# A change to a kernel

A Trainium2 kernel in Tile for eight cores. Each change is traced through the code before it is run; then its result is given, and at the end why.

## The inputs

From the reference program:

~~~python
D_MODEL = 1024
BATCH = 1
SEQ = 2048
DEPTH = 1
GRID_W = 64
CTX_LEN = 256
N_MOD = 6
H_ATTN = 8
KV_ATTN = 2
HD_ATTN = 64
GQA_GROUP = H_ATTN // KV_ATTN
ATTN_WIDTH = H_ATTN * HD_ATTN
KV_WIDTH = KV_ATTN * HD_ATTN
ROPE_THETA = 10000.0
ROPE_PAIRS_AXIS = HD_ATTN // 4
Q_BLOCK = 128
H_GDN = 4
DK_GDN = 128
DV_GDN = 128
GDN_QK = H_GDN * DK_GDN
GDN_QKV_WIDTH = H_GDN * (2 * DK_GDN + DV_GDN)
GDN_WIDTH = H_GDN * DV_GDN
GDN_CHUNK = 64
SHORT_CONV = 3
MIX_WIDTH = ATTN_WIDTH + GDN_WIDTH
IN_SPLITS = (ATTN_WIDTH, KV_WIDTH, KV_WIDTH, GDN_QKV_WIDTH, GDN_WIDTH, H_GDN, H_GDN, H_GDN, H_GDN)
IN_WIDTH = ATTN_WIDTH + 2 * KV_WIDTH + GDN_QKV_WIDTH + GDN_WIDTH + 4 * H_GDN
D_FF = 2816
FFN_CONV = 3
EPS = 1e-6
kernel_name = "hymba_style_attn_gdn_dit_block"
_drawn_inputs = setup_float32
def setup_float32(seed: int = 0) -> dict:
    key = jax.random.key(0)
    ks = jax.random.split(key, 24)
    f32 = jnp.float32
    L = DEPTH
    def normal(k, shape, scale):
        return scale * jax.random.normal(k, shape, f32)
    def gain(k, shape):
        return 1.0 + 0.05 * jax.random.normal(k, shape, f32)
    a_log = jnp.log(jax.random.uniform(ks[12], (2, L, H_GDN), f32, 1.0, 16.0))
    dt = jnp.exp(jax.random.uniform(ks[13], (2, L, H_GDN), f32, float(np.log(1e-3)), float(np.log(1e-1))))
    dt_bias = dt + jnp.log(-jnp.expm1(-dt))
    return {
        "x": normal(ks[0], (BATCH, SEQ, D_MODEL), 1.0),
        "c": normal(ks[1], (BATCH, D_MODEL), 1.0),
        "ctx": normal(ks[2], (BATCH, CTX_LEN, D_MODEL), 1.0),
        "c_ctx": normal(ks[3], (D_MODEL,), 1.0),
        "w_mod": normal(ks[4], (L, D_MODEL, N_MOD * D_MODEL), 0.5 * D_MODEL ** -0.5),
        "b_mod": normal(ks[5], (L, N_MOD * D_MODEL), 0.02),
        "norm1_g": gain(ks[6], (L, D_MODEL)),
        "w_in": normal(ks[7], (L, D_MODEL, IN_WIDTH), D_MODEL ** -0.5),
        "q_norm_g": gain(ks[8], (L, HD_ATTN)),
        "k_norm_g": gain(ks[9], (L, HD_ATTN)),
        "attn_out_g": gain(ks[10], (L, ATTN_WIDTH)),
        "conv_qkv_w": normal(ks[11], (L, SHORT_CONV, GDN_QKV_WIDTH), SHORT_CONV ** -0.5),
        "a_log_f": a_log[0],
        "a_log_b": a_log[1],
        "dt_bias_f": dt_bias[0],
        "dt_bias_b": dt_bias[1],
        "gdn_norm_g": gain(ks[14], (L, DV_GDN)),
        "w_out": normal(ks[15], (L, MIX_WIDTH, D_MODEL), MIX_WIDTH ** -0.5),
        "norm2_g": gain(ks[16], (L, D_MODEL)),
        "w_up": normal(ks[17], (L, D_MODEL, 2 * D_FF), D_MODEL ** -0.5),
        "ffn_conv_w": normal(ks[18], (L, FFN_CONV, 2 * D_FF), FFN_CONV ** -0.5),
        "ffn_conv_b": normal(ks[19], (L, 2 * D_FF), 0.02),
        "w_down": normal(ks[20], (L, D_FF, D_MODEL), D_FF ** -0.5),
        "final_norm_g": gain(ks[21], (D_MODEL,)),
    }
def setup_float32(seed=0):
    import zlib
    import numpy as np
    out = dict(_drawn_inputs(seed))
    spreads = {}
    factors = {'ctx': 5.204,
     'norm1_g': 4.635,
     'q_norm_g': 8.0,
     'k_norm_g': 8.0,
     'attn_out_g': 25.66,
     'a_log_f': 3.335,
     'gdn_norm_g': 7.881,
     'norm2_g': 3.79,
     'ffn_conv_b': 8.0}
    for name, (base, spread) in spreads.items():
        noise = np.random.default_rng([zlib.crc32(name.encode()), seed]).standard_normal(out[name].shape)
        drawn = base * np.exp(spread * noise) if base else spread * noise
        out[name] = jnp.asarray(drawn.astype(out[name].dtype))
    for name, factor in factors.items():
        out[name] = (out[name] * factor).astype(out[name].dtype)
    return out
def setup_inputs():
    return {k: jnp.asarray(v).astype(jnp.bfloat16) for k, v in setup_float32(0).items()}
~~~

## The kernel

This version passes the check below. Parts that the changes do not touch are left out, as marked.

~~~python
import numpy as np
from concourse import mybir
import concourse.bass as bass
BF = mybir.dt.bfloat16
F16 = mybir.dt.float16
F32 = mybir.dt.float32
A = mybir.ActivationFunctionType
OP = mybir.AluOpType
X = mybir.AxisListType.X
GROUPS = [list(range(8))]
AXES = ("core_a", "core_b", "hbm")
EPS = 1e-6
NH = 258
NC_ = 292
def input_shard_spec():
    return {"w_mod": (None, None, AXES), "b_mod": (None, AXES)}
def _tables():
    t = np.arange(2048)
    row = (t // 64).astype(np.float32)
    col = (t % 64).astype(np.float32)
    inv = (10000.0 ** (-np.arange(16, dtype=np.float32) / 16)).astype(np.float32)
    ang = np.concatenate([row[:, None] * inv, col[:, None] * inv], -1).astype(np.float32)
    rope = np.concatenate([np.cos(ang), np.sin(ang)], -1).astype(np.float32)
    tri = np.zeros((8, 128, 11, 128), np.float32)
    hm = np.ones((8, 128, 4), np.float32)
# ... lines 26 to 45 left out
    return rope, tri.reshape(8, 128, 1408), hm, np.eye(128, dtype=np.float32)
def kernel(tc, ins, outs):
    nc = tc.nc
    V, S, T, G = nc.vector, nc.scalar, nc.tensor, nc.gpsimd
# ... lines 50 to 55 left out
    pid = nc.sync.partition_id()
    def exchange(parts, sync, kind="rearrange", pattern="R p S f -> S p R f"):
        with tc.collective(replica_groups=GROUPS, shared_outs=sync, sems=1) as cc:
            (recv,) = cc.sems
            inc = 0
            for dst, src in parts:
                inc += cc.remote_dma_broadcast_einops(dst, src, remote_sem=recv, **{kind: pattern})
            cc.wait_inc(recv, inc, acquire=sync)
    persist = tc.sbuf_pool(name="persist", bufs=1)
    P = persist.__enter__()
# ... lines 66 to 68 left out
    AP_ = a_cm.__enter__()
    ps_cm = tc.psum_pool(name="psp", bufs=2)
    PS = ps_cm.__enter__()
    W = AP_.tile([128, 8, 2832], BF, name="W")
    h = AP_.tile([128, 8, NC_], F16, name="h")
    NS = 416
    rg = AP_.tile([128, 8, NS], F32, name="rg")
    sg32 = AP_.tile([128, 8, NS], F32, name="sg32")
    sa = AP_.tile([64, 8, 544], F16, name="sa")
    sav = AP_.tile([128, 8, 196], BF, name="sav")
    e_cm = tc.sbuf_pool(name="epool", bufs=1, side="right")
    AE = e_cm.__enter__()
    wm = AE.tile([128, 8, 768], BF, name="wm")
    xt = AE.tile([128, 3, 1024], BF, name="xt")
    prow = AE.tile([84, 128], BF, name="prow")
    warm = P.tile([128, 1], F32, name="warm")
# ... lines 85 to 88 left out
    eye = P.tile([128, 128], F32, name="eye")
# ... lines 90 to 102 left out
    NPR = r
# ... lines 104 to 119 left out
    rp = C1.tile([128, 2, 64], F32, name="rp")
    nc.sync.dma_start(out=rp[:], in_=d_rope[bass.ds(pid * 256, 256), :].rearrange("(t p) c -> p t c", p=128))
    hm = P.tile([128, 4], F32, name="hm")
    nc.sync.dma_start(out=hm[:], in_=d_hm[bass.ds(pid, 1), :, :].rearrange("o p c -> p (o c)"))
    gqk_b = C1.tile([128, 2, 64], BF, name="gqk_b")
    nc.sync.dma_start(out=gqk_b[:, 0, :], in_=ins["q_norm_g"].broadcast_to([128, 64]))
    nc.sync.dma_start(out=gqk_b[:, 1, :], in_=ins["k_norm_g"].broadcast_to([128, 64]))
    abp_b = C1.tile([128, 16], BF, name="abp_b")
# ... lines 128 to 131 left out
    tri = C1.tile([128, 11, 128], F32, name="tri")
    nc.sync.dma_start(out=tri[:], in_=d_tri[bass.ds(pid, 1), :, :].rearrange("o p (a b) -> p (o a) b", a=11))
    fgb = P.tile([128, 1024], BF, name="fgb")
    nc.sync.dma_start(out=fgb[:], in_=ins["final_norm_g"][:].unsqueeze(0).broadcast_to([128, 1024]))
    eyeb = P.tile([128, 128], BF, name="eyeb")
    eyeh = P.tile([128, 128], F16, name="eyeh")
    V.tensor_copy(eyeb[:], eye[:])
    V.tensor_copy(eyeh[:], eye[:])
    mh = P.tile([128, 32], F32, name="mh")
    V.memset(mh[:], -0.5)
    epst = P.tile([128, 1], F32, name="epst")
    V.memset(epst[:], EPS)
    onesb = P.tile([128, 128], BF, name="onesb")
    V.memset(onesb[:], 1.0 / 1024)
    ones32 = P.tile([128, 128], F32, name="ones32")
    V.memset(ones32[:], 1.0)
    one1 = P.tile([128, 1], BF, name="one1")
    V.memset(one1[:], 1.0)
    pT_ps = PS.tile([128, 84], BF, name="pT_ps", tag="hs", bufs=1)
    T.transpose(pT_ps[:, 0:NPR], prow[0:NPR, :], eyeb[0:NPR, 0:NPR])
    pT = P.tile([128, 84], F32, name="pT")
    V.tensor_copy(pT[:, 0:NPR], pT_ps[:, 0:NPR])
    sc_ = AE.tile([128, 8, 2], F16, name="sc_")
    S.activation(sc_[:].rearrange("p k w -> p w k"), pT[:, 0:16].rearrange("p (w k) -> p w k", w=2), A.Silu)
    m_ps = PS.tile([128, 6, 2], F32, name="m_ps", tag="hs", bufs=1)
# ... lines 157 to 159 left out
    mine = P.tile([128, 6, 2], F32, name="mine")
    ob = offs["b_mod"]
    V.tensor_tensor(out=mine[:], in0=m_ps[:], in1=pT[:, ob:ob + 6].unsqueeze(2).broadcast_to([128, 6, 2]), op=OP.add)
    every = P.tile([128, 48, 2], F32, name="every")
    exchange([(every[:].rearrange("p (r b) w -> p r (b w)", r=8), mine[:].rearrange("p b w -> p (b w)"))], [every[:]],
             kind="repeat", pattern="R p f -> S p R f")
    ss = AE.tile([128, 3], F32, name="ss")
    sqj = AE.tile([128, 1024], BF, name="sqj")
    V.memset(ss[:], 1.0)
    nrow = [128, 128, 36]
    xh = AE.tile([128, 3, 1024], F16, name="xh")
    rs = AE.tile([128, 3], F32, name="rs")
# ... lines 172 to 174 left out
        V.tensor_scalar(out=rs[0:n, i:i + 1], in0=ss[0:n, i:i + 1], scalar1=1.0 / 1024, scalar2=EPS, op0=OP.mult, op1=OP.add)
        G.tensor_tensor(out=rs[0:n, i:i + 1], in0=rs[0:n, i:i + 1], in1=mh[0:n, 0:1], op=OP.pow)
        V.tensor_scalar(out=xh[0:n, i, :], in0=xt[0:n, i, :], scalar1=rs[0:n, i:i + 1], scalar2=None, op0=OP.mult)
    tps = []
    for k2 in range(4):
        tp = PS.tile([128, 2, NC_], F16, name="tp", tag="g", bufs=5)
# ... lines 181 to 188 left out
    xT = P.tile([128, 8, NH], BF, name="xT")
    with tc.high_priority(offset=-250):
        for k in range(8):
            tb = PS.tile([128, 260], BF, name="tb", tag="hm", bufs=1)
# ... lines 193 to 201 left out
    a1 = P.tile([128, 8, 2], F32, name="a1")
    n1 = offs["norm1_g"]
    V.tensor_scalar(out=a1[:], in0=every[:, 8:16, :], scalar1=1.0, scalar2=None, op0=OP.add)
    V.tensor_tensor(out=a1[:], in0=a1[:], in1=pT[:, n1:n1 + 8].unsqueeze(2).broadcast_to([128, 8, 2]), op=OP.mult)
# ... lines 206 to 215 left out
    AP_ = q_cm.__enter__()
    hc4 = AP_.tile([128, 8, 4, 32], F16, name="hc4")
    V.tensor_copy(hc4[:], h[:, :, 259:291].unsqueeze(2).broadcast_to([128, 8, 4, 32]))
    V.tensor_scalar(out=h[:, :, 0:259:258], in0=h[:, :, 0:259:258], scalar1=hm[:, 0:1], scalar2=None, op0=OP.mult)
    V.tensor_scalar(out=h[:, :, 257:292:34], in0=h[:, :, 257:292:34], scalar1=hm[:, 1:2], scalar2=None, op0=OP.mult)
    gqk = C1.tile([128, 2, 64], F32, name="gqk")
    G.tensor_scalar(out=gqk[:, 0, :], in0=gqk_b[:, 0, :], scalar1=0.125, scalar2=0.0, op0=OP.mult, op1=OP.add)
    G.tensor_copy(gqk[:, 1, :], gqk_b[:, 1, :])
    rt = C1.tile([128, 2, 2, 4, 32], F32, name="rt")
# ... lines 225 to 230 left out
    ge = AP_.tile([128, 3, 3, 8], F32, name="ge")
    araw = AP_.tile([128, 3, 8], F32, name="araw")
    V.tensor_copy(ge[:, :, 2, :], abp_b[:, 0:8].unsqueeze(1).broadcast_to([128, 3, 8]))
    def project(t):
# ... lines 235 to 238 left out
        if lat:
            q_ps = PS.tile([128, 8, 64], F32, name="q_ps", tag="g", bufs=5)
            for k in range(8):
                T.matmul(q_ps[:].rearrange("p a b -> p (a b)"), lh(k), W[:, k, 0:512], start=(k == 0), stop=(k == 7))
        kv_ps = PS.tile([128, 272], F32, name="kv_ps", tag="g" if lat else "att_o", bufs=5 if lat else 1)
# ... lines 244 to 250 left out
    def finish(t, q_ps, kv_ps):
        lat = t < 2
        nt = 128 if lat else 32
        nq = 10 if lat else 2
        h0 = 10 - nq
        qk = AP_.tile([128, 10, 64], F32, name="qk", bufs=2)
        sq = AP_.tile([128, 10, 64], F32, name="sq", bufs=2)
# ... lines 258 to 261 left out
        if lat:
            S.activation(qk[:, 0:8, :], q_ps[:], A.Copy)
        S.activation(qk[:, 8:10, :], kps, A.Copy)
        st = AP_.tile([128, 10], F32, name="st", bufs=2)
        V.tensor_reduce(out=st[:, h0:10], in_=sq[:, h0:10], op=OP.add, axis=X)
        S.activation(st[:, h0:10], st[:, h0:10], A.Sqrt, bias=epst[:, 0:1], scale=1.0 / 64)
        V.reciprocal(st[:, h0:10], st[:, h0:10])
        qr = AP_.tile([128, 10, 64], F16, name="qr", bufs=2)
        stb = st[:, h0:10].unsqueeze(2).broadcast_to([128, nq, 64])
        if lat:
            m4 = AP_.tile([128, 4, 10, 32], F32, name="m4", bufs=2)
            rr = AP_.tile([128, 10, 64], F32, name="rr", bufs=2)
            for j, half in enumerate((0, 1, 1, 0)):
                eng = V if j < 3 else G
                for w, (ha, hb) in enumerate(((0, 8), (8, 10))):
                    eng.tensor_tensor(out=m4[:, j, ha:hb, :], in0=qk[:, ha:hb, 32 * half:32 * half + 32],
                                      in1=rt[:, t, w, j, :].unsqueeze(1).broadcast_to([128, hb - ha, 32]), op=OP.mult)
            V.tensor_tensor(out=rr[:, :, 0:32], in0=m4[:, 0], in1=m4[:, 1], op=OP.subtract)
            V.tensor_tensor(out=rr[:, :, 32:64], in0=m4[:, 2], in1=m4[:, 3], op=OP.add)
            V.tensor_tensor(out=qr[:], in0=rr[:], in1=stb, op=OP.mult)
        else:
            V.tensor_tensor(out=qk[:, 8:10, :], in0=qk[:, 8:10, :], in1=gqk[:, 1, :].unsqueeze(1).broadcast_to([128, 2, 64]), op=OP.mult)
            V.tensor_tensor(out=qr[:, 8:10, :], in0=qk[:, 8:10, :], in1=stb, op=OP.mult)
        if lat:
            tq = PS.tile([64, 8, 128], F16, name="tq", tag="g", bufs=5)
# ... lines 287 to 289 left out
        tk = PS.tile([64, 2, 128], F16, name="tk", tag="hm", bufs=1)
# ... lines 291 to 293 left out
        for g in range(2):
            S.activation(sa[:, 4 * g:4 * g + 4, ko:ko + nt], tk[:, g, 0:nt].unsqueeze(1).broadcast_to([64, 4, nt]), A.Copy)
    def gates_in(t, kv_ps):
        for g in range(2):
            vsrc = kv_ps[:, 128 + 64 * g:192 + 64 * g].unsqueeze(1).broadcast_to([128, 4, 64])
            vdst = savs[t][:, 4 * g:4 * g + 4, 0:64]
            if t < 2:
                S.activation(vdst, vsrc, A.Copy)
            else:
                S.activation(vdst, vsrc, A.Copy, scale=hm[:, 2:3])
        V.tensor_tensor(out=araw[:, t, :], in0=kv_ps[:, 256:264], in1=abp_b[:, 8:16], op=OP.add)
        V.tensor_scalar(out=ge[:, t, 1, :], in0=kv_ps[:, 264:272], scalar1=-1.0, scalar2=85.0, op0=OP.mult, op1=OP.min)
# ... lines 306 to 310 left out
    V.tensor_scalar(out=ge[:, :, 0, :], in0=araw[:], scalar1=-1.0, scalar2=None, op0=OP.mult)
    V.tensor_tensor(out=ge[:, :, 0, :], in0=araw[:], in1=ge[:, :, 0, :], op=OP.min)
    S.activation(ge[:], ge[:], A.Exp)
    S.activation(warm[:], ge[:, 0, 0, 0:1], A.Silu)
    ra = C1.tile([128, 8, 544], F16, name="ra")
    V.memset(ra[64:128], 0.0)
    V.memset(ra[64:65, :, 256:512], 64.0)
    rv = C1.tile([128, 8, 196], BF, name="rv")
# ... lines 319 to 321 left out
    nrm_ps = PS.tile([128, 3, 4, 2], F32, name="nrm_ps", tag="att_o", bufs=1)
    for c3 in (1, 0, 2):
        for hh in range(4):
            blk = 4 * c3 + hh
            u_ps = PS.tile([128, NC_], F32, name="u_ps", tag="g", bufs=5)
            for k in range(8):
                T.matmul(u_ps[:], W[:, k, 768 + 128 * blk:896 + 128 * blk], h[:, k, :], start=(k == 0), stop=(k == 7))
            tcv = AP_.tile([128, 290], F32, name="tcv", bufs=3)
            S.activation(tcv[:], u_ps[:, 1:291], A.Copy, scale=pT[:, cw + 12 + blk:cw + 13 + blk])
            V.scalar_tensor_tensor(out=tcv[:], in0=u_ps[:, 0:290], scalar=pT[:, cw + blk:cw + blk + 1], in1=tcv[:], op0=OP.mult, op1=OP.add)
            V.scalar_tensor_tensor(out=tcv[:], in0=u_ps[:, 2:292], scalar=pT[:, cw + 24 + blk:cw + 25 + blk], in1=tcv[:], op0=OP.mult, op1=OP.add)
            dl_ = sg[:, hh, 0:768].rearrange("p (t e) -> p t e", t=2)[:, :, 128 * c3:128 * c3 + 128]
            S.activation(dl_, tcv[:, 0:256].rearrange("p (t e) -> p t e", t=2), A.Silu)
            if c3:
                S.activation(sg[:, hh, 768 + 32 * (c3 - 1):800 + 32 * (c3 - 1)], tcv[:, 258:290], A.Silu)
            else:
                pass
        for t in range(2):
# ... lines 340 to 344 left out
        if c3 < 2:
            s4 = AP_.tile([128, 4, 3, 128], BF, name="s4")
# ... lines 347 to 349 left out
            if c3:
                v4 = sg[:, 0:4, 768:800].unsqueeze(2).broadcast_to([128, 4, 4, 32])
                V.tensor_tensor(out=s4[:, :, 2, :].rearrange("p h (a b) -> p h a b", a=4), in0=v4, in1=v4, op=OP.mult)
            for hh in range(4):
                for t in range(3 if c3 else 2):
                    T.matmul(nrm_ps[:, t, hh, 1 - c3:2 - c3], s4[:, hh, t, :], one1[:], start=True, stop=True)
                if c3 == 0:
                    T.matmul(nrm_ps[:, 2, hh, 1:2], s4[:, hh, 0, :], one1[:], start=True, stop=True)
    exchange([(rg[:], sg32[:])], [rg[:]])
    lnn = AP_.tile([128, 3, 16], F32, name="lnn")
    V.tensor_copy(lnn[:, 0, 0:4], sg[:, 0:4, 256:257].rearrange("p a b -> p (a b)"))
    V.tensor_scalar(out=lnn[:, :, 0:8], in0=ge[:, :, 0, :], scalar1=1.0, scalar2=None, op0=OP.add)
    V.tensor_scalar(out=lnn[:, :, 8:16], in0=nrm_ps[:].rearrange("p t h q -> p t (h q)"), scalar1=EPS, scalar2=None, op0=OP.add)
    S.activation(lnn[:], lnn[:], A.Ln)
    S.activation(warm[:], lnn[:, 0, 0:1], A.Exp)
    V.tensor_scalar(out=araw[:], in0=araw[:], scalar1=0.0, scalar2=None, op0=OP.max)
    gp = AP_.tile([128, 3, 8, 4], F32, name="gp")
    V.tensor_scalar(out=ge[:, :, 1, :], in0=ge[:, :, 1, :], scalar1=1.0, scalar2=None, op0=OP.add)
    V.reciprocal(gp[:, :, :, 1], ge[:, :, 1, :])
    V.tensor_tensor(out=araw[:], in0=araw[:], in1=lnn[:, :, 0:8], op=OP.add)
    V.scalar_tensor_tensor(out=gp[:, :, :, 0], in0=araw[:], scalar=-1.0, in1=ge[:, :, 2, :], op0=OP.mult, op1=OP.mult)
    for d in range(2):
        V.tensor_scalar(out=gp[:, :, 4 * d:4 * d + 4, 2:4], in0=lnn[:, :, 8:16].rearrange("p t (h q) -> p t h q", q=2), scalar1=-0.5, scalar2=None, op0=OP.mult)
    gx = C1.tile([128, 8, 12], F32, name="gx")
    gr = C1.tile([128, 8, 12], F32, name="gr")
    for t in range(2):
        V.tensor_copy(gx[:, 0:4, 4 * t:4 * t + 4], gp[:, t, 0:4])
        V.tensor_copy(gx[:, 4:8, 4 - 4 * t:8 - 4 * t], gp[:, t, 4:8])
    V.tensor_scalar(out=gx[:, :, 8:12], in0=gp[:, 2], scalar1=hm[:, 2:3], scalar2=None, op0=OP.mult)
    exchange([(gr[:], gx[:])], [gr[:]])
    dirv = pid // 4
    wk32 = C1.tile([128, 18, 192], F32, name="wk32")
    wk = wk32[:].bitcast(BF)
    rgf = rg[:].rearrange("p r e -> p (r e)")
    with nc.allow_non_contiguous_dma("chunk reorder"):
        for m in range(2):
            for kv in range(2):
# ... lines 387 to 391 left out
    kc = C1.tile([128, 256], F16, name="kc")
# ... lines 393 to 395 left out
    vc = C1.tile([128, 2, 65], BF, name="vc")
    V.memset(vc[:], 1.0)
    with nc.allow_low_precision("three of the four summands are exact zeros"):
        V.tensor_reduce(out=vc[:, :, 0:64], in_=rv[:, :, 130:194].rearrange("p (m i) e -> p m e i", m=2), op=OP.add, axis=X)
    def kblk(kb):
        if kb < 16:
            return ra[:, kb // 2, 256 + 128 * (kb % 2):384 + 128 * (kb % 2)]
        return kc[:, 128 * (kb - 16):128 * (kb - 15)]
    def vblk(kb):
        if kb < 16:
            return rv[:, kb // 2, 65 * (kb % 2):65 * (kb % 2) + 65]
        return vc[:, kb - 16, :]
    oat = C1.tile([128, 18, 64], BF, name="oat")
    V.memset(oat[:, 0:18:17, :], 0.0)
    marks = {}
    def max_units(qg):
        mc = C1.tile([128, 4], F16, name="mc", bufs=2)
        for qi in range(4):
            qt = 4 * qg + qi
            mp = C1.tile([128, 5], F32, name="mp", bufs=2)
            qap = ra[:, qt // 2, 128 * (qt % 2):128 * (qt % 2) + 128]
            for s in range(5):
                wd = 512 if s < 4 else 256
                m_ps2 = PS.tile([128, 512], F32, name="m_ps2", tag="hm", bufs=1)
                T.matmul(m_ps2[:, 0:wd], qap, ra[:, 2 * s:2 * s + 2, 256:512] if s < 4 else kc[:], start=True, stop=True)
                V.tensor_reduce(out=mp[:, s:s + 1], in_=m_ps2[:, 0:wd], op=OP.max, axis=X)
                if s == 4:
                    mx = C1.tile([128, 1], F32, name="mx", bufs=2)
                    V.tensor_reduce(out=mx[:], in_=mp[:], op=OP.max, axis=X)
                    V.tensor_scalar(out=mc[:, qi:qi + 1], in0=mx[:], scalar1=-1.0 / 64, scalar2=None, op0=OP.mult)
                yield "m"
        r_ps = PS.tile([128, 512], F32, name="r_ps", tag="hm", bufs=1)
        for qi in range(4):
            T.matmul(r_ps[64:65, 128 * qi:128 * qi + 128], mc[:, qi:qi + 1], eyeh[:], start=True, stop=True)
        V.tensor_copy(ra[64:65, 2 * qg:2 * qg + 2, 0:256], r_ps[64:65, :].rearrange("p (a b) -> p a b", a=2))
        yield "m"
    def exp_units(qg):
        o_ps2 = PS.tile([128, 4, 65], F32, name="o_ps2", tag="att_o", bufs=1)
        for kb in range(18):
            s_ps2 = PS.tile([128, 512], F32, name="s_ps2", tag="hs", bufs=1)
            T.matmul(s_ps2[:], kblk(kb), ra[:, 2 * qg:2 * qg + 2, 0:256], start=True, stop=True)
            pt = C1.tile([128, 512], BF, name="pt", bufs=4)
            S.activation(pt[:], s_ps2[:], A.Exp)
            for qi in range(4):
                T.matmul(o_ps2[:, qi, :], pt[:, 128 * qi:128 * qi + 128], vblk(kb), start=(kb == 0 and qi == 0), stop=(kb == 17 and qi == 3))
            if kb == 17:
                rec = C1.tile([128, 4], F32, name="rec", bufs=2)
                V.reciprocal(rec[:], o_ps2[:, :, 64])
                V.tensor_tensor(out=oat[:, 1 + 4 * qg:5 + 4 * qg, :], in0=o_ps2[:, :, 0:64], in1=rec[:].unsqueeze(2).broadcast_to([128, 4, 64]), op=OP.mult)
            yield "e"
    def units():
        yield from max_units(0)
        for qg in range(4):
            e = exp_units(qg)
            m = max_units(qg + 1) if qg < 3 else iter(())
            while True:
                a = next(m, None)
                if a:
                    yield a
                b = next(e, None)
                if b:
                    yield b
                if not a and not b:
                    break
    uq = units()
    def pump(n):
        for _ in range(n):
            if marks:
                with tc.issue_after(marks["gates"]), tc.issue_after(marks["ee"]):
                    next(uq, None)
            else:
                next(uq, None)
    pump(34)
    gv = C1.tile([128, 18, 4], F32, name="gv")
    gs = C1.tile([128, 2, 4], F32, name="gs")
    gd = C1.tile([128, 18, 4], F32, name="gd")
    V.tensor_reduce(out=gs[:], in_=gr[:, :, 8:12].rearrange("p (m i) e -> p m e i", m=2), op=OP.add, axis=X)
    gcp = C1.tile([128, 8, 8], F32, name="gcp")
    V.tensor_copy(gcp[:], gr[:, :, 0:8])
    V.tensor_tensor(out=gd[:, 0], in0=gs[:, 1], in1=gs[:, 0], op=OP.subtract)
    V.tensor_tensor(out=gd[:, 1], in0=gs[:, 0], in1=gs[:, 1], op=OP.subtract)
    for R in range(8):
        V.tensor_tensor(out=gd[:, 2 + 2 * R:4 + 2 * R].rearrange("p a b -> p (a b)"), in0=gcp[:, 7 - R], in1=gcp[:, R], op=OP.subtract)
    V.scalar_tensor_tensor(out=gv[:, 0:2], in0=gd[:, 0:2], scalar=hm[:, 3:4], in1=gs[:], op0=OP.mult, op1=OP.add)
    V.scalar_tensor_tensor(out=gv[:, 2:18].rearrange("p a b -> p (a b)"), in0=gd[:, 2:18].rearrange("p a b -> p (a b)"), scalar=hm[:, 3:4],
                           in1=gcp[:].rearrange("p a b -> p (a b)"), op0=OP.mult, op1=OP.add)
    zs = P.tile([128, 3, 4, 128], BF, name="zs")
    with tc.high_priority(offset=-1500):
        hz = AP_.tile([128, 8, 128], F16, name="hz")
# ... lines 485 to 487 left out
        for t in range(3):
            z_ps = PS.tile([128, 512], F32, name="z_ps", tag="g", bufs=5)
            for k in range(8):
                T.matmul(z_ps[:], h[:, k, 1 + 128 * t:129 + 128 * t] if t < 2 else hz[:, k, :], W[:, k, 2304:2816], start=(k == 0), stop=(k == 7))
            S.activation(zs[:, t].rearrange("p a b -> p (a b)"), z_ps[:], A.Copy)
    frow = AP_.tile([128, 2, 128], BF, name="frow")
    fw = ins["ffn_conv_w"][0].rearrange("j (n q) -> (j n) q", q=128)
# ... lines 495 to 497 left out
    fT = P.tile([128, 176], F32, name="fT")
    f_ps = PS.tile([128, 176], BF, name="f_ps", tag="g", bufs=5)
# ... lines 500 to 502 left out
    a2 = P.tile([128, 8], F32, name="a2")
    n2 = offs["norm2_g"]
    V.tensor_scalar(out=a2[:], in0=every[:, 32:40, 0], scalar1=1.0, scalar2=None, op0=OP.add)
    V.tensor_tensor(out=a2[:], in0=a2[:], in1=pT[:, n2:n2 + 8], op=OP.mult)
# ... lines 507 to 509 left out
    F = f_cm.__enter__()
    wupr = ins["w_up"][0].rearrange("(k p) (w n) -> p k w n", p=128, w=2)
    wog = F.tile([128, 4, 1024], BF, name="wog")
    woa = F.tile([128, 4, 1024], BF, name="woa")
# ... lines 514 to 517 left out
    agb = P.tile([128, 4], BF, name="agb")
    with nc.allow_non_contiguous_dma("tiny gain"):
        nc.sync.dma_start(out=agb[:], in_=ins["attn_out_g"][0].rearrange("(h p) -> p h", p=128))
    ag = P.tile([128, 4], F32, name="ag")
    G.tensor_copy(ag[:], agb[:])
    wups = []
    for c in range(11):
        wt = F.tile([128, 8, 2, 256], BF, name="wup", bufs=5)
        wups.append(wt)
        if c < 5:
            G.tensor_copy(wt[:, 0, :, 0:1], wk[:, 17, 0:1].unsqueeze(1).broadcast_to([128, 2, 1]))
        for w in range(2):
            nc.sync.dma_start(out=wt[:, :, w, :], in_=wupr[:, :, w, 256 * c:256 * c + 256])
    cpool_cm = tc.sbuf_pool(name="cpool", bufs=1, reuse_waits="tile")
    C = cpool_cm.__enter__()
    lvl = C.tile([128, 8, 128], BF, name="lvl")
    G.tensor_copy(lvl[:], tri[:, 3:11, :])
    mskb = C.tile([128, 4, 128], BF, name="mskb")
    for j in range(4):
        G.tensor_copy(mskb[:, j, :], tri[:, 1, :])
    strb = C.tile([128, 128], BF, name="strb")
    V.tensor_copy(strb[:], tri[:, 2, :])
    gc_ps = PS.tile([128, 64], F32, name="gc_ps", tag="g", bufs=5)
    gcol = C.tile([128, 18], F32, name="gcol")
    V.tensor_copy(gcol[:], gv[:, :, 0])
    T.matmul(gc_ps[:, 0:18], tri[:, 0, :], gcol[:], start=True, stop=True)
    T.matmul(gc_ps[:, 18:36], ones32[:], gcol[:], start=True, stop=True)
    gc = C.tile([128, 36], F32, name="gc")
    V.tensor_copy(gc[:], gc_ps[:, 0:36])
    gck = C.tile([128, 18], F32, name="gck")
    V.tensor_tensor(out=gck[:], in0=gc[:, 0:18], in1=gv[:, :, 2], op=OP.subtract)
    be = gv[:, :, 1]
    ee = C.tile([128, 6, 18], F32, name="ee")
    V.tensor_tensor(out=ee[:, 0], in0=gc[:, 0:18], in1=gv[:, :, 2], op=OP.add)
    V.tensor_tensor(out=ee[:, 1], in0=gc[:, 18:36], in1=gck[:], op=OP.subtract)
    V.tensor_copy(ee[:, 2], gc[:, 18:36])
    V.tensor_copy(ee[:, 3], gv[:, :, 2])
    V.tensor_tensor(out=ee[:, 4], in0=gc[:, 0:18], in1=gv[:, :, 3], op=OP.add)
    V.tensor_copy(ee[:, 5], gv[:, :, 3])
    marks["ee"] = S.activation(ee[:], ee[:], A.Exp).ins
    V.tensor_scalar(out=ee[:, 4:6], in0=ee[:, 4:6], scalar1=float(128 ** -0.5), scalar2=None, op0=OP.mult)
    V.tensor_tensor(out=ee[:, 0], in0=ee[:, 0], in1=be, op=OP.mult)
    marks["gates"] = V.tensor_tensor(out=ee[:, 3], in0=ee[:, 3], in1=be, op=OP.mult).ins
    beg, kd, dl, ber, eq, rq = (ee[:, j] for j in range(6))
    kbg = C.tile([128, 18, 128], BF, name="kbg")
    kdc = C.tile([128, 18, 128], BF, name="kdc")
    vb = C.tile([128, 18, 128], BF, name="vb")
    wT = C.tile([128, 18, 128], BF, name="wT")
    u = C.tile([128, 18, 128], BF, name="u")
    iT = C.tile([128, 16, 128], BF, name="iT")
    ogt = C.tile([128, 18, 128], BF, name="ogt")
    V.memset(ogt[:, 0:18:17, :], 0.0)
    ogf = ogt[:].rearrange("p a b -> p (a b)")
    Sf = C.tile([128, 128], F32, name="Sf")
    V.memset(Sf[:], 0.0)
    Sb0 = C.tile([128, 128], BF, name="Sb", bufs=3)
    V.memset(Sb0[:], 0.0)
    state = {"Sb": Sb0}
    def gtile(dt=F32, name="gps"):
        return PS.tile([128, 4, 128], dt, name=name, tag="g", bufs=5)
    Am = C.tile([128, 18, 128], BF, name="Am")
    At = C.tile([128, 18, 128], BF, name="At")
    Dm = C.tile([128, 18, 128], BF, name="Dm")
    XY0 = {}
    Rps = {}
    def decay_a(g0, gn):
        R_ps = gtile(name="R_ps")
        for j in range(gn):
            T.matmul(R_ps[:, j, :], gck[:, g0 + j:g0 + j + 1].broadcast_to([128, 128]), eye[:], start=(j == 0), stop=False)
        T.matmul(R_ps[:, 0:gn, :], eyeb[:], mskb[:, 0:gn, :], start=False, stop=True)
        for j in range(gn):
            S.activation(Dm[:, g0 + j, :], R_ps[:, j, :], A.Exp, scale=-1.0, bias=gc[:, g0 + j:g0 + j + 1])
    def decay_b(g0, gn):
        sl = slice(g0, g0 + gn)
        E = G if g0 >= 8 else V
        Ds = C.tile([128, 4, 128], BF, name="Ds", bufs=3)
        E.tensor_tensor(out=Ds[:, 0:gn, :], in0=Dm[:, sl, :], in1=strb[:].unsqueeze(1).broadcast_to([128, gn, 128]), op=OP.mult)
        kk_ps = gtile(name="kk_ps")
        for j in range(gn):
            T.matmul(kk_ps[:, j, :], wk[:, g0 + j, 128:256], wk[:, g0 + j, 128:256], start=True, stop=True)
        for j in range(gn):
            n = g0 + j
            V.scalar_tensor_tensor(out=Am[:, n, :], in0=kk_ps[:, j, :], scalar=ber[:, n:n + 1], in1=Ds[:, j, :], op0=OP.mult, op1=OP.mult)
        E.tensor_tensor(out=Am[:, sl, :], in0=Am[:, sl, :], in1=eyeb[:].unsqueeze(1).broadcast_to([128, gn, 128]), op=OP.add)
    def decay_c(g0, gn):
        sl = slice(g0, g0 + gn)
        E = G if g0 >= 8 else V
        at_ps = gtile(BF, "at_ps")
        for j in range(gn):
            T.transpose(at_ps[:, j, :], Am[:, g0 + j, :], eyeb[:])
        S.activation(At[:, sl, :], at_ps[:, 0:gn, :], A.Copy)
        XY = C.tile([128, 2, 4, 128], BF, name="XY", bufs=8)
        E.tensor_tensor(out=XY[:, 0, 0:gn, :], in0=Am[:, sl, :], in1=lvl[:, 0, :].unsqueeze(1).broadcast_to([128, gn, 128]), op=OP.mult)
        E.tensor_tensor(out=XY[:, 1, 0:gn, :], in0=At[:, sl, :], in1=lvl[:, 7, :].unsqueeze(1).broadcast_to([128, gn, 128]), op=OP.mult)
        return XY
    def level_a(g0, gn, lev, XY):
        b_ps = gtile(name="b_ps")
        for j in range(gn):
            T.matmul(b_ps[:, j, :], At[:, g0 + j, :], XY[:, 0, j, :], start=True, stop=True)
        Rm = C.tile([128, 4, 128], BF, name="Rm", bufs=3)
        V.tensor_tensor(out=Rm[:, 0:gn, :], in0=b_ps[:, 0:gn, :], in1=lvl[:, lev, :].unsqueeze(1).broadcast_to([128, gn, 128]), op=OP.mult)
        return Rm
    def level_b(g0, gn, lev, XY, Rm):
        XY2 = C.tile([128, 2, 4, 128], BF, name="XY", bufs=8)
        for w in range(1 if lev == 6 else 0, 2):
            xy_ps = gtile(name="xy_ps")
            for j in range(gn):
                if w:
                    T.matmul(xy_ps[:, j, :], Rm[:, j, :], XY[:, 1, j, :], start=True, stop=True)
                else:
                    T.matmul(xy_ps[:, j, :], XY[:, 1, j, :], Rm[:, j, :], start=True, stop=True)
            S.activation(XY2[:, w, 0:gn, :], xy_ps[:, 0:gn, :], A.Copy)
        return XY2
    def stage_out(g0, gn, XY):
        Y = XY[:, 1]
        lq = max(g0, 2)
        nq = g0 + gn - lq
        w_ps = gtile(name="w_ps")
        for j in range(gn):
            T.matmul(w_ps[:, j, :], kbg[:, g0 + j, :], Y[:, j, :], start=True, stop=True)
        S.activation(wT[:, g0:g0 + gn, :], w_ps[:, 0:gn, :], A.Copy)
        u_ps2 = gtile(name="u_ps2")
        for j in range(gn):
            T.matmul(u_ps2[:, j, :], Y[:, j, :], vb[:, g0 + j, :], start=True, stop=True)
        S.activation(u[:, g0:g0 + gn, :], u_ps2[:, 0:gn, :], A.Copy)
    def stage_kv(g0, gn):
        kt_ps = gtile(BF, "kt_ps")
        for j in range(gn):
            T.transpose(kt_ps[:, j, :], wk[:, g0 + j, 128:256], eyeb[:])
        for j in range(gn):
            n = g0 + j
            S.activation(kdc[:, n, :], kt_ps[:, j, :], A.Copy, scale=kd[:, n:n + 1])
        V.tensor_tensor(out=kbg[:, g0:g0 + gn, :], in0=kt_ps[:, 0:gn, :], in1=beg[:, g0:g0 + gn].unsqueeze(2).broadcast_to([128, gn, 128]), op=OP.mult)
        vt_ps = gtile(BF, "vt_ps")
        for j in range(gn):
            T.transpose(vt_ps[:, j, :], wk[:, g0 + j, 256:384], eyeb[:])
        for j in range(gn):
            n = g0 + j
            S.activation(vb[:, n, :], vt_ps[:, j, :], A.Copy, scale=gv[:, n, 1:2])
    def stage_intra(g0, gn):
        lq = max(g0, 2)
        nq = g0 + gn - lq
        qk_ps = gtile(name="qk_ps")
        for j in range(nq):
            T.matmul(qk_ps[:, j, :], wk[:, lq + j, 0:128], wk[:, lq + j, 128:256], start=True, stop=True)
        it = C.tile([128, 4, 128], BF, name="it", bufs=2)
        V.tensor_tensor(out=it[:, 0:nq, :], in0=qk_ps[:, 0:nq, :], in1=Dm[:, lq:g0 + gn, :], op=OP.mult)
        it_ps = gtile(BF, "it_ps")
        for j in range(nq):
            T.transpose(it_ps[:, j, :], it[:, j, :], eyeb[:])
        S.activation(iT[:, lq - 2:lq - 2 + nq, :], it_ps[:, 0:nq, :], A.Copy)
    def scan(g0, gn):
        for n in range(g0, g0 + gn):
            Sb = state["Sb"]
            s_ps = PS.tile([128, 2, 128], F32, name="s_ps", tag="g", bufs=5)
            vn = C.tile([128, 128], BF, name="vn", bufs=3)
            T.matmul(s_ps[:, 0, :], wT[:, n, :], Sb[:], start=True, stop=True)
            V.tensor_tensor(out=vn[:], in0=u[:, n, :], in1=s_ps[:, 0, :], op=OP.subtract)
            if n < 17:
                T.matmul(s_ps[:, 1, :], kdc[:, n, :], vn[:], start=True, stop=True)
                Sb2 = C.tile([128, 128], BF, name="Sb", bufs=3)
                V.scalar_tensor_tensor(out=Sb2[:], in0=Sf[:], scalar=dl[:, n:n + 1], in1=s_ps[:, 1, :], op0=OP.mult, op1=OP.add)
                V.scalar_tensor_tensor(out=Sf[:], in0=Sf[:], scalar=dl[:, n:n + 1], in1=s_ps[:, 1, :], op0=OP.mult, op1=OP.add)
                state["Sb"] = Sb2
            if n >= 2:
                oo_ps = PS.tile([128, 2, 128], F32, name="oo_ps", tag="g", bufs=5)
                T.matmul(oo_ps[:, 0, :], wk[:, n, 0:128], Sb[:], start=True, stop=True)
                T.matmul(oo_ps[:, 1, :], iT[:, n - 2, :], vn[:], start=True, stop=True)
                o1 = C.tile([128, 128], F32, name="o1", bufs=2)
                S.activation(o1[:], oo_ps[:, 0, :], A.Copy, scale=eq[:, n:n + 1])
                owk = C.tile([128, 128], BF, name="owk", bufs=4)
                V.scalar_tensor_tensor(out=owk[:], in0=oo_ps[:, 1, :], scalar=rq[:, n:n + 1], in1=o1[:], op0=OP.mult, op1=OP.add)
                m = n - 2
                nc.sync.dma_start(out=ogf[:, bass.ds(dirv * (128 * (15 - 2 * m)) + 128 + 128 * m, 128)], in_=owk[:])
            pump(2)
    groups = [(0, 4), (4, 4), (8, 4), (12, 4), (16, 2)]
    for g in groups[0:3]:
        decay_a(*g)
    XYs = {}
    for i, g in enumerate(groups):
        decay_b(*g)
        if i + 3 < 5:
            decay_a(*groups[i + 3])
        pump(1)
        XYs[g] = decay_c(*g)
        pump(1)
    work = [(lev, g) for lev in range(1, 7) for g in groups]
    rm = {}
    for i in range(len(work) + 1):
        if i < len(work):
            lev, g = work[i]
            rm[g] = level_a(*g, lev, XYs[g])
        if i > 0:
            lev, g = work[i - 1]
            XYs[g] = level_b(*g, lev, XYs[g], rm[g])
            pump(2)
            if lev == 2:
                stage_kv(*g)
                pump(2)
            if lev == 4:
                stage_intra(*g)
                pump(2)
    for g in groups:
        stage_out(*g, XYs[g])
        scan(*g)
    pump(1000)
    g2r = P.tile([128, 1024], F32, name="g2r")
    dg = P.tile([128, 128], F32, name="dg")
    for hf in range(2):
        g_ps = PS.tile([128, 512], F32, name="g_ps", tag="g", bufs=5)
        for b in range(4):
            V.tensor_scalar(out=dg[:], in0=eye[:], scalar1=every[:, 40 + 4 * hf + b, 0:1], scalar2=None, op0=OP.mult)
            T.matmul(g_ps[:, 128 * b:128 * b + 128], ones32[:], dg[:], start=True, stop=True)
        V.tensor_copy(g2r[:, 512 * hf:512 * hf + 512], g_ps[:])
    S.activation(warm[:], oat[:, 16, 0:1], A.Silu)
    zf = zs[:].rearrange("p a b c -> p (a b c)")
    S.activation(zf, zf, A.Silu)
    S.activation(warm[:], zs[:, 0, 0, 0:1], A.Square)
    S.activation(warm[:], warm[:], A.Sqrt)
    ao = P.tile([128, 8, 3, 64], BF, name="ao")
    go = P.tile([128, 8, 3, 128], BF, name="go")
    V.memset(ao[:, :, 2, :], 0.0)
    V.memset(go[:, :, 2, :], 0.0)
    def out_exchange(dst, src):
        e = src.shape[2]
        exchange([(dst[:, :, 0:2, :].rearrange("p r t e -> p r (t e)"), src[:, 1:17, :].rearrange("p (s t) e -> p s (t e)", t=2)),
                  (dst[127:128, :, 2, :], src[127:128, 0:16:2, :]),
                  (dst[0:1, :, 2, :], src[0:1, 3:18:2, :])], [dst[:]])
# ... lines 746 to 751 left out
    D_ = d_cm.__enter__()
    dps_cm = tc.psum_pool(name="dps", bufs=2)
    DP = dps_cm.__enter__()
    def rsqrt(t, src, scale):
        S.activation(t, src, A.Sqrt, bias=epst[:, 0:1], scale=scale)
        V.reciprocal(t, t)
    he = P.tile([128, 2], BF, name="he")
    V.tensor_copy(he[:, 0:1], eyeb[:, 127:128])
    V.tensor_copy(he[:, 1:2], eyeb[:, 0:1])
    def to_channel(dst, blk, rs, gain, ev):
        dgs = D_.tile([128, 2, 128], BF, name="dgs", bufs=4)
        dgh = D_.tile([128, 2], BF, name="dgh", bufs=4)
        for t in range(2):
            V.tensor_scalar(out=dgs[:, t, :], in0=eyeb[:], scalar1=rs[t], scalar2=None, op0=OP.mult)
        V.tensor_scalar(out=dgh[:], in0=he[:], scalar1=rs[2], scalar2=None, op0=OP.mult)
        ps = DP.tile([128, NH], F32, name="tr_ps", tag="mm", bufs=5)
        for t in range(2):
            T.matmul(ps[:, 1 + 128 * t:129 + 128 * t], blk(t), dgs[:, t, :], start=True, stop=True)
        T.matmul(ps[:, 0:258:257], blk(2), dgh[:], start=True, stop=True)
        if ev:
            V.tensor_scalar(out=dst, in0=ps[:], scalar1=gain, scalar2=None, op0=OP.mult)
        else:
            S.activation(dst, ps[:], A.Copy, scale=gain)
    og = D_.tile([128, 4, 3, 128], BF, name="og")
    sG = D_.tile([128, 4, 3], F32, name="sG")
    zg = D_.tile([128, 4, 3, 128], BF, name="zg")
    mgT = D_.tile([128, 4, NH], BF, name="mgT")
    gj = D_.tile([128, 128], BF, name="gj")
    gsq = D_.tile([128, 2, 3, 128], BF, name="gsq")
    for hp in range(2):
        hs = slice(2 * hp, 2 * hp + 2)
        V.tensor_tensor(out=og[:, hs], in0=go[:, hs], in1=go[:, 4 + 2 * hp:6 + 2 * hp], op=OP.add)
    for hh in range(2):
        for t in range(3):
            S.activation(gj[:], og[:, hh, t, :], A.Square, accum_out=sG[:, hh, t:t + 1])
    V.tensor_tensor(out=gsq[:], in0=og[:, 2:4], in1=og[:, 2:4], op=OP.mult)
    V.tensor_reduce(out=sG[:, 2:4, :], in_=gsq[:], op=OP.add, axis=X)
    V.tensor_tensor(out=zg[:], in0=og[:], in1=zs[:].rearrange("p t h e -> p h t e"), op=OP.mult)
# ... lines 790 to 793 left out
    sA = D_.tile([128, 3], F32, name="sA")
    asq = D_.tile([128, 8, 64], BF, name="asq")
    oaT = D_.tile([128, 4, NH], BF, name="oaT")
# ... lines 797 to 799 left out
    aoc = D_.tile([128, 3, 8, 64], BF, name="aoc")
# ... lines 801 to 803 left out
    wdn = D_.tile([128, 22, 1024], BF, name="wdn")
    wdr = ins["w_down"][0].rearrange("(j p) n -> p j n", p=128)
    for j in range(0, 22, 4):
        e = min(j + 4, 22)
        G.tensor_copy(wdn[:, j:e, 0:1], ao[:, 0, 0, 0:1].unsqueeze(1).broadcast_to([128, e - j, 1]))
        nc.sync.dma_start(out=wdn[:, j:e, :], in_=wdr[:, j:e, :])
    x1 = D_.tile([128, 8, NH], F32, name="x1")
    n2_ps = DP.tile([128, 8, 3], F32, name="n2_ps", tag="st")
    for db in range(8):
        p_ps = DP.tile([128, NH], F32, name="p_ps", tag="mm", bufs=5)
# ... lines 814 to 817 left out
        V.scalar_tensor_tensor(out=x1[:, db, :], in0=p_ps[:], scalar=every[:, 16 + db, 0:1], in1=xT[:, db, :], op0=OP.mult, op1=OP.add)
        xs = D_.tile([128, NH], BF, name="xs", bufs=2)
        S.activation(xs[:], x1[:, db, :], A.Square)
        T.matmul(n2_ps[:, db, 0:1], xs[:, 1:129], one1[:], start=True, stop=True)
        T.matmul(n2_ps[:, db, 1:2], xs[:, 129:257], one1[:], start=True, stop=True)
        T.matmul(n2_ps[0:2, db, 2:3], xs[:, 0:258:257], one1[:], start=True, stop=True)
    n2c = D_.tile([128, 3], F32, name="n2c")
    V.memset(n2c[:], 1.0)
    V.tensor_reduce(out=n2c[:, 0:2], in_=n2_ps[:, :, 0:2].rearrange("p d c -> p c d"), op=OP.add, axis=X)
    V.tensor_reduce(out=n2c[0:2, 2:3], in_=n2_ps[0:2, :, 2:3].rearrange("p d c -> p c d"), op=OP.add, axis=X)
    rsqrt(n2c[:], n2c[:], 1.0 / 1024)
    S.activation(warm[:], n2c[:, 0:1], A.Silu)
    r2 = DP.tile([128, NH], F32, name="r2", tag="st")
    for t in range(2):
        T.matmul(r2[:, 1 + 128 * t:129 + 128 * t], n2c[:, t:t + 1].broadcast_to([128, 128]), eye[:], start=True, stop=True)
    T.matmul(r2[:, 0:258:257], n2c[0:2, 2:3].broadcast_to([2, 128]), eye[0:2, 0:2], start=True, stop=True)
    h2 = D_.tile([128, 8, NH], F16, name="h2")
    for db in range(8):
        tn = D_.tile([128, NH], F32, name="tn", bufs=4)
        V.tensor_tensor(out=tn[:], in0=x1[:, db, :], in1=r2[:], op=OP.mult)
        if db % 2:
            G.tensor_scalar(out=h2[:, db, :], in0=tn[:], scalar1=a2[:, db:db + 1], scalar2=every[:, 24 + db, 0:1], op0=OP.mult, op1=OP.add)
        else:
            S.activation(h2[:, db, :], tn[:], A.Identity, scale=a2[:, db:db + 1], bias=every[:, 24 + db, 0:1])
    V.tensor_scalar(out=h2[:, :, 0], in0=h2[:, :, 0], scalar1=hm[:, 0:1], scalar2=None, op0=OP.mult)
    V.tensor_scalar(out=h2[:, :, 257], in0=h2[:, :, 257], scalar1=hm[:, 1:2], scalar2=None, op0=OP.mult)
    act = D_.tile([128, 22, 256], BF, name="act")
    for j in range(22):
        wt = wups[j // 2]
        us = []
        for w in range(2):
            blk = j + 22 * w
            p_ps = DP.tile([128, NH], F32, name="p_ps", tag="mm", bufs=5)
            for k in range(8):
                T.matmul(p_ps[:], wt[:, k, w, 128 * (j % 2):128 * (j % 2) + 128], h2[:, k, :], start=(k == 0), stop=(k == 7))
            uu = D_.tile([128, 256], F32, name=f"uu{w}", bufs=2)
            S.activation(uu[:], p_ps[:, 1:257], A.Identity, scale=fT[:, 44 + blk:45 + blk], bias=fT[:, 132 + blk:133 + blk])
            V.scalar_tensor_tensor(out=uu[:], in0=p_ps[:, 0:256], scalar=fT[:, blk:blk + 1], in1=uu[:], op0=OP.mult, op1=OP.add)
            V.scalar_tensor_tensor(out=uu[:], in0=p_ps[:, 2:258], scalar=fT[:, 88 + blk:89 + blk], in1=uu[:], op0=OP.mult, op1=OP.add)
            us.append(uu)
        sgt = D_.tile([128, 256], BF, name="sgt", bufs=2)
        S.activation(sgt[:], us[0][:], A.Silu)
        G.tensor_tensor(out=act[:, j, :], in0=sgt[:], in1=us[1][:], op=OP.mult)
    eye2 = D_.tile([128, 128], F32, name="eye2")
    V.tensor_copy(eye2[:, 0:1], act[:, 1, 0:1])
    V.tensor_copy(eye2[:], eye[:])
    x1t = D_.tile([128, 2, 1024], F32, name="x1t")
    for t in range(2):
        for hf in range(2):
            xp = DP.tile([128, 512], F32, name="xp", tag="st")
            for b in range(4):
                T.transpose(xp[:, 128 * b:128 * b + 128], x1[:, 4 * hf + b, 1 + 128 * t:129 + 128 * t], eye2[:])
            S.activation(x1t[:, t, 512 * hf:512 * hf + 512], xp[:], A.Copy)
    f_cm.__exit__(None, None, None)
    y_cm = tc.sbuf_pool(name="ypool", bufs=1, side="right", reuse_waits="tile")
    Yp = y_cm.__enter__()
    s3 = D_.tile([128, 2, 2], F32, name="s3")
    r3 = D_.tile([128, 2], F32, name="r3")
    x2 = Yp.tile([128, 2, 1024], F32, name="x2")
    ysb = Yp.tile([128, 2, 1024], BF, name="ysb")
    yall = [Yp.tile([128, 8, 1024], BF, name=f"yall{t}") for t in range(2)]
    for t in range(2):
        for hf in range(2):
            sl = slice(512 * hf, 512 * hf + 512)
            p_ps = DP.tile([128, 512], F32, name="p_ps", tag="mm", bufs=5)
            for j in range(22):
                T.matmul(p_ps[:], act[:, j, 128 * t:128 * t + 128], wdn[:, j, sl], start=(j == 0), stop=(j == 21))
            V.tensor_tensor(out=x2[:, t, sl], in0=p_ps[:], in1=g2r[:, sl], op=OP.mult)
            V.tensor_tensor(out=x2[:, t, sl], in0=x2[:, t, sl], in1=x1t[:, t, sl], op=OP.add)
            xsq = D_.tile([128, 512], BF, name="xsq", bufs=2)
            S.activation(xsq[:], x2[:, t, sl], A.Square, accum_out=s3[:, t, hf:hf + 1])
        V.tensor_tensor(out=r3[:, t:t + 1], in0=s3[:, t, 0:1], in1=s3[:, t, 1:2], op=OP.add)
        V.tensor_scalar(out=r3[:, t:t + 1], in0=r3[:, t:t + 1], scalar1=1.0 / 1024, scalar2=EPS, op0=OP.mult, op1=OP.add)
        G.tensor_tensor(out=r3[:, t:t + 1], in0=r3[:, t:t + 1], in1=mh[:, 0:1], op=OP.pow)
# ... lines 892 to 902 left out
~~~

## The check

Each version is built for the chip and then run in the instruction-level simulator with its race detector on. The run must end, and the outputs must be finite and agree with the reference within bounds. A version can fail by a data race, a semaphore race, a deadlock, NaN or inf, wrong values, a read of memory that it has not written, or a refusal by the build. The simulator fills memory that was never written with NaN and refuses most reads of bytes that still belong to an earlier tile. Tile gives a tile its slot at its first write; tiles of one tag take their slots in the order in which the code first writes them, while other ready work may be reordered; a deadlock over slots is found when the kernel is built.

## Change 1, to the kernel above

~~~diff
--- before.py
+++ after.py
@@ -416,7 +416,7 @@
             qap = ra[:, qt // 2, 128 * (qt % 2):128 * (qt % 2) + 128]
             for s in range(5):
                 wd = 512 if s < 4 else 256
-                m_ps2 = PS.tile([128, 512], F32, name="m_ps2", tag="hm", bufs=1)
+                m_ps2 = PS.tile([128, 512], F32, name="m_ps2", **(dict(tag="g", bufs=5) if qg == 0 else dict(tag="hm", bufs=1)))
                 T.matmul(m_ps2[:, 0:wd], qap, ra[:, 2 * s:2 * s + 2, 256:512] if s < 4 else kc[:], start=True, stop=True)
                 V.tensor_reduce(out=mp[:, s:s + 1], in_=m_ps2[:, 0:wd], op=OP.max, axis=X)
                 if s == 4:
@@ -443,29 +443,26 @@
                 V.reciprocal(rec[:], o_ps2[:, :, 64])
                 V.tensor_tensor(out=oat[:, 1 + 4 * qg:5 + 4 * qg, :], in0=o_ps2[:, :, 0:64], in1=rec[:].unsqueeze(2).broadcast_to([128, 4, 64]), op=OP.mult)
             yield "e"
-    def units():
-        yield from max_units(0)
+    def chain_m():
         for qg in range(4):
-            e = exp_units(qg)
-            m = max_units(qg + 1) if qg < 3 else iter(())
-            while True:
-                a = next(m, None)
-                if a:
-                    yield a
-                b = next(e, None)
-                if b:
-                    yield b
-                if not a and not b:
-                    break
-    uq = units()
-    def pump(n):
-        for _ in range(n):
-            if marks:
-                with tc.issue_after(marks["gates"]), tc.issue_after(marks["ee"]):
-                    next(uq, None)
-            else:
-                next(uq, None)
-    pump(34)
+            yield from max_units(qg)
+            done.append(qg)
+    done = []
+    def chain_e():
+        for qg in range(4):
+            while qg not in done:
+                next(um, None)
+            yield from exp_units(qg)
+    um, ue = chain_m(), chain_e()
+    def pump(nm, ne=0):
+        for u_, n in ((um, nm), (ue, ne)):
+            for _ in range(n):
+                if marks:
+                    with tc.issue_after(marks["gates"]), tc.issue_after(marks["ee"]):
+                        next(u_, None)
+                else:
+                    next(u_, None)
+    pump(22)
     gv = C1.tile([128, 18, 4], F32, name="gv")
     gs = C1.tile([128, 2, 4], F32, name="gs")
     gd = C1.tile([128, 18, 4], F32, name="gd")
@@ -641,19 +638,20 @@
             T.matmul(u_ps2[:, j, :], Y[:, j, :], vb[:, g0 + j, :], start=True, stop=True)
         S.activation(u[:, g0:g0 + gn, :], u_ps2[:, 0:gn, :], A.Copy)
     def stage_kv(g0, gn):
+        sl = slice(g0, g0 + gn)
         kt_ps = gtile(BF, "kt_ps")
         for j in range(gn):
             T.transpose(kt_ps[:, j, :], wk[:, g0 + j, 128:256], eyeb[:])
-        for j in range(gn):
-            n = g0 + j
-            S.activation(kdc[:, n, :], kt_ps[:, j, :], A.Copy, scale=kd[:, n:n + 1])
-        V.tensor_tensor(out=kbg[:, g0:g0 + gn, :], in0=kt_ps[:, 0:gn, :], in1=beg[:, g0:g0 + gn].unsqueeze(2).broadcast_to([128, gn, 128]), op=OP.mult)
+        kt = C.tile([128, 4, 128], BF, name="kt", bufs=2)
+        S.activation(kt[:, 0:gn, :], kt_ps[:, 0:gn, :], A.Copy)
+        G.tensor_tensor(out=kbg[:, sl, :], in0=kt[:, 0:gn, :], in1=beg[:, sl].unsqueeze(2).broadcast_to([128, gn, 128]), op=OP.mult)
         vt_ps = gtile(BF, "vt_ps")
         for j in range(gn):
             T.transpose(vt_ps[:, j, :], wk[:, g0 + j, 256:384], eyeb[:])
-        for j in range(gn):
-            n = g0 + j
-            S.activation(vb[:, n, :], vt_ps[:, j, :], A.Copy, scale=gv[:, n, 1:2])
+        vt = C.tile([128, 4, 128], BF, name="vt", bufs=2)
+        S.activation(vt[:, 0:gn, :], vt_ps[:, 0:gn, :], A.Copy)
+        G.tensor_tensor(out=vb[:, sl, :], in0=vt[:, 0:gn, :], in1=be[:, sl].unsqueeze(2).broadcast_to([128, gn, 128]), op=OP.mult)
+        G.tensor_tensor(out=kdc[:, sl, :], in0=kt[:, 0:gn, :], in1=kd[:, sl].unsqueeze(2).broadcast_to([128, gn, 128]), op=OP.mult)
     def stage_intra(g0, gn):
         lq = max(g0, 2)
         nq = g0 + gn - lq
@@ -689,7 +687,7 @@
                 V.scalar_tensor_tensor(out=owk[:], in0=oo_ps[:, 1, :], scalar=rq[:, n:n + 1], in1=o1[:], op0=OP.mult, op1=OP.add)
                 m = n - 2
                 nc.sync.dma_start(out=ogf[:, bass.ds(dirv * (128 * (15 - 2 * m)) + 128 + 128 * m, 128)], in_=owk[:])
-            pump(2)
+            pump(1, 2)
     groups = [(0, 4), (4, 4), (8, 4), (12, 4), (16, 2)]
     for g in groups[0:3]:
         decay_a(*g)
@@ -698,9 +696,9 @@
         decay_b(*g)
         if i + 3 < 5:
             decay_a(*groups[i + 3])
-        pump(1)
+        pump(0, 1)
         XYs[g] = decay_c(*g)
-        pump(1)
+        pump(1, 1)
     work = [(lev, g) for lev in range(1, 7) for g in groups]
     rm = {}
     for i in range(len(work) + 1):
@@ -710,17 +708,15 @@
         if i > 0:
             lev, g = work[i - 1]
             XYs[g] = level_b(*g, lev, XYs[g], rm[g])
-            pump(2)
+            pump(1, i % 5 == 0)
             if lev == 2:
                 stage_kv(*g)
-                pump(2)
             if lev == 4:
                 stage_intra(*g)
-                pump(2)
     for g in groups:
         stage_out(*g, XYs[g])
         scan(*g)
-    pump(1000)
+    pump(0, 100)
     g2r = P.tile([128, 1024], F32, name="g2r")
     dg = P.tile([128, 128], F32, name="dg")
     for hf in range(2):
~~~

### Trace

1. The diff by hunk.
 - Hunk 1: `m_ps2` for `qg == 0` moves from PSUM tag "hm" (1 slot) to "g" (5 slots). Other `qg` stay in "hm".
 - Hunk 2: `units()` becomes two generators, `chain_m` and `chain_e`, with a list `done`. `pump` takes `nm, ne`. The first call is `pump(22)` instead of `pump(34)`.
 - Hunk 3: `stage_kv` gets new SBUF tiles `kt` and `vt` (bufs 2, pool `C`). `kbg`, `vb`, `kdc` are now written by GpSimd.
 - Hunks 4 to 6: pump counts in `scan`, the decay loop, the level loop and the tail. Two `pump(2)` calls go.

2. Slots of hunk 1. `m_ps2` is `[128, 512]` F32, 2048 bytes, one bank, the same as `q_ps` or `z_ps` in "g". Banks: g 5 + hm 1 + hs 1 + att_o 1 = 8, unchanged. `max_units(0)` makes 4 × 5 = 20 tiles in "g", each written by one matmul with `start=True` and freed by one `V.tensor_reduce`. At s = 4 only columns 0:256 are written, and `in_=m_ps2[:, 0:wd]` reads 0:256. No stale byte is read.

3. Can "g" now close a cycle? In code order it holds `u_ps`, then 20 `m_ps2`, then `z_ps` × 3, `f_ps`, `gc_ps`. The z block sits under `tc.high_priority(offset=-1500)` and must take slots after the 20 maxima, which read `ra` and `kc`, both filled before that point of the program. Nothing in the maxima reads `zs`, `hz` or anything later. `gc_ps` feeds `ee` and so `marks["gates"]`; would a maximum in "g" wait for that mark? `pump(22)` runs while `marks = {}`, so the `else` branch is taken and those 20 reduces carry no such edge. The chain runs one way: exchange, maxima, z, f, gc, gates.

4. Generators, first trips. `max_units` yields 20 + 1 = 21 times. In `pump(22)` calls 1 to 21 are all of qg 0, including the `r_ps` copy into `ra[64:65, 0:2, 0:256]`. Call 22 resumes, returns, runs `done.append(qg)` with 0, and issues the first unit of qg 1 in "hm". `done` is bound after `def chain_m` but before any `next`, so the closure finds it. `range(i % 5 == 0)` gets a bool, which Python's range accepts.

5. Counts through the loops. Decay loop, 5 groups: each `pump(0, 1)` and `pump(1, 1)` give m 1, e 2; totals m = 27, e = 10. Level loop, i = 1..30: m +30 = 57; e at i = 5, 10, ..., 30, +6 = 16. Scan, 18 steps of `pump(1, 2)`: m = 75, e = 52.
 - Query group 1 starts at e unit 19, in scan step 2, with m = 59. `done` holds 1 from m call 43 on.
 - Group 2 starts at e unit 37, in scan step 11, with m = 68; it needs 64.
 - Group 3 starts at e unit 55, in `pump(0, 100)`, with m = 75; it needs 85. `while qg not in done: next(um, None)` issues the remaining 9 units, and the tenth call appends 3. The loop ends because `um` cannot exhaust without that append.
 The remaining e units number 72 − 52 = 20, fewer than 100, so every `oat` block is written before `out_exchange`.

6. Does running the maxima further ahead change what they read? `qap` includes row 64 of its own queries, and the K columns hold 64.0 there. The maximum of group qg must see row 64 at zero. It is written only by the final unit of the same group, `V.tensor_copy(ra[64:65, 2 * qg:2 * qg + 2, 0:256], ...)`, after all 20 reductions. Groups occupy disjoint column blocks, so a lead of one or two groups alters no value. `exp_units(qg)` is issued only once `done` holds qg, which puts its read of row 64 later in the code than that write, and Tile orders the pair.

7. Small rings. `mc`, `mp` and `mx` (bufs 2) belong to the m chain only; `pt`, `rec`, "hs" and "att_o" in this phase belong to the e chain only. "hm" after the first unit of qg 1 has only m tiles. Can the two chains hold each other's slots? The e chain needs a row from the m chain, while the m chain needs nothing from the e chain. There is no cross wait. For units under `issue_after`, the edges concern Vector and Scalar instructions after `gates` and `ee`. Those two depend on `gv`, `tri` and `gc_ps`, never on a unit traced under the marks. The one m unit of qg 1 issued before the marks frees "hm" by its own reduce.

8. The accumulation in `o_ps2` has `start=(kb == 0 and qi == 0)` and one tile per group in its own bank. The only other "att_o" tiles came earlier. The clearing of the bits at the first matmul therefore stays within one live group, which is what the Trainium skill's PSUM page asks for two groups in one bank and quadrant.

9. `stage_kv` operands. `kt_ps` is a BF16 PSUM tile and GpSimd cannot reach PSUM, as the Trainium skill states. The new lines put a Scalar copy first: `S.activation(kt[:, 0:gn, :], kt_ps[:, 0:gn, :], A.Copy)`, and likewise `vt`. All three `G.tensor_tensor` read `kt`/`vt` and `ee`/`gv` slices, all in SBUF. `be[:, sl]` has step 4 and is broadcast along the last axis: shape `[128, gn, 128]`, matching out and in0. Mixed BF16 and F32 inputs on GpSimd appear also in `act = sgt * uu`. `kd`, `beg`, `be` are written before: `ee` finishes ahead of the decay calls, `gv` earlier still.

10. Bytes and values. For (16, 2) only 0:2 of `kt` and `vt` is written, and only 0:gn is read. `kdc`, `kbg`, `vb` are covered for n = 0..17 by the five groups at lev 2; `stage_out` and `scan` read them afterwards. The copy from BF16 to BF16 is exact and then one product is rounded to BF16, as before, so the numbers do not move.

11. Ring of `kt`. The third `kt` waits for the first group's `kdc` product, the last of three GpSimd instructions. Those wait for `vt`, whose Scalar copy comes earlier in code than the third `kt` copy. The order is consistent with code order; no wait points backward. GpSimd's decay work for groups at 8 and above precedes the levels. Core-to-core order on GpSimd is not at stake, since each product stays on its own partitions.

12. SBUF space: growth is 2 × 1024 for `kt` plus 2 × 1024 for `vt` = 4096 bytes per partition in `C`. Printed sizes with 32-byte padding: P 26816, C1 43744, F 57344, C 78368 + 4096 = 82464; the sum is 210368. The Trainium skill gives about 208 KiB usable, so about 2400 bytes remain if these four pools share the space and nothing large is in left-out lines. The sum was 206272 before. Tiles in the unprinted lines could use that remainder, and those lines cannot be read. On the printed lines the pools fit.

13. Removed waits: the old Scalar and Vector evacuations of `kt_ps` and `vt_ps` are replaced by one Scalar copy each, which releases the "g" slot alone. Dropping two `pump(2)` calls removes only issue positions, and step 5 shows no unit is lost.

14. Weighing. No printed line fails. The riskiest new access is the use of "g" by the qg 0 maxima ahead of `z_ps` and `gc_ps`; the empty `marks` during `pump(22)` and the reduce after each matmul close it. For the e chain, the `while qg not in done` line guards the row-64 read. The remaining doubt is the thin space margin of step 12. The forecast is a pass.

Verdict before the run: it passes the check (chance of passing: 82 in 100).

### Result

The version passed the check.

## Why change 1 passed

A near version produced NaN or inf:

~~~text
concourse.bass_interp.WorkerFailure: Worker process crashed during simulation: 1 (exit code 1), 2 (exit code 1), 3 (exit code 1), 4 (exit code 1), 5 (exit code 1), 6 (exit code 1), 7 (exit code 1), 8 (exit code 1)
Worker 1 raised bass_rust.NonfiniteError: dt.float32@s_ps2_2883_set:[[512, 128], [1, 512]]_acted has 5486 nonfinite elements, 8.3709716796875%
(The other workers' errors are in this exception's `raised`, and on stderr.)
~~~

From that version to this one:

~~~diff
--- before.py
+++ after.py
@@ -447,6 +447,10 @@
         for qg in range(4):
             yield from max_units(qg)
+            done.append(qg)
+    done = []
     def chain_e():
         for qg in range(4):
+            while qg not in done:
+                next(um, None)
             yield from exp_units(qg)
     um, ue = chain_m(), chain_e()
@@ -459,5 +463,5 @@
                 else:
                     next(u_, None)
-    pump(21)
+    pump(22)
     gv = C1.tile([128, 18, 4], F32, name="gv")
     gs = C1.tile([128, 2, 4], F32, name="gs")
@@ -713,6 +717,4 @@
         stage_out(*g, XYs[g])
         scan(*g)
-    pump(0, 18)
-    pump(100)
     pump(0, 100)
     g2r = P.tile([128, 1024], F32, name="g2r")
~~~

`exp_units(3)` could most easily have broken: it needs row 64 of its queries, the scaled negative maximum, to be in `ra` first. Tile orders a read after a write that stands earlier in the code, so issue order decides the value.

In this version the m calls number 22 + 5 + 30 + 18 = 75 and the e calls 10 + 6 + 36 = 52 when the scan ends. `pump(0, 100)` reaches e unit 55, the first of group 3, with only 75 of the 84 m units issued. `while qg not in done:` then draws the last 9, the `r_ps` copy into `ra[64:65, ...]` among them, and a tenth call appends 3.

The near version had no `done` and no such loop. Starting from `pump(21)`, its m count was 74 when the scan ended, and `pump(0, 18)` then issued e units 53 to 70. Units 55 to 70 are `kb` 0 to 15 of group 3, placed ahead of the m units that write its row. That row still held the zero of `V.memset(ra[64:128], 0.0)`, so `A.Exp` took scores with no maximum subtracted. The message, nonfinite values in an activation of `s_ps2`, fits that overflow; it names no group, but the counts leave only group 3, since `pump(21)` already issues all 21 units of group 0. Groups 1 and 2 were covered in both versions: m was 58 and 67 in the near one, against 42 and 63 needed.

On a chip. No chip run of this version is shown, and a pass in the simulator leaves that open.

The trace in hindsight. Step 5 decided it, with step 6: the counts 75, 52 and 9 recount, and the loop over `done` is the real guard. Step 14 put the use of "g" first and this guard second; the near run shows the guard was the sharper risk.

Step 11 is false in "Those wait for `vt`": of the three GpSimd products only `vb` reads `vt`; `kbg` and `kdc` read `kt`. Its finding about the ring still holds.

Step 12 recounts to 210368 bytes, but whether other pools stayed live rested on left-out lines. The pass settles that the version fits, and that no slot cycle came from putting the maxima in "g".

To carry over. When one interleaved generator is split into two with separate pump counts, count the calls of each up to every hand-over and find the line that forces the producer's write to be issued before the consumer's read.
